# A change to a kernel

A Trainium2 kernel in Tile. Each change is traced through the code before it is run; then its result is given, and at the end why.

## The inputs

From the reference program:

~~~python
D_MODEL = 1024
BATCH = 1
SEQ = 1024
DEPTH = 2
DEC_BATCH = 8
DEC_SEQ = 1
PAST_LEN = 8192
PAGE_SIZE = 128
N_META = 16
N_MIXERS = 2
N_SSD_LAYERS = (DEPTH + 1) // 2
N_LRU_LAYERS = DEPTH // 2
CONV_WIDTH = 4
EPS = 1e-6
SSD_EXPAND = 2
D_INNER = SSD_EXPAND * D_MODEL
SSD_HEAD_DIM = 64
SSD_HEADS = D_INNER // SSD_HEAD_DIM
SSD_GROUPS = 8
SSD_HPG = SSD_HEADS // SSD_GROUPS
SSD_STATE = 128
SSD_CHUNK = 128
SSD_CONV_DIM = D_INNER + 2 * SSD_GROUPS * SSD_STATE
SSD_IN_DIM = D_INNER + SSD_CONV_DIM + SSD_HEADS
D_RNN = D_MODEL
LRU_BLOCKS = 8
LRU_BLOCK_W = D_RNN // LRU_BLOCKS
LRU_C = 8.0
D_FF = 4 * D_MODEL
kernel_name = "hybrid_ssd_rglru_decode_step"
~~~

The reference program's inputs, by name, type and shape:

~~~text
x_prompt: float32 [1, 1024, 1024]
x_sample: float32 [8, 1, 1024]
state_ssd_conv: float32 [1, 8, 3, 4096]
state_ssd_h: float32 [1, 8, 32, 64, 128]
state_lru_conv: float32 [1, 8, 3, 1024]
state_lru_h: float32 [1, 8, 1024]
meta_tokens: float32 [16, 1024]
norm_mix_pre: float32 [2, 1024]
norm_mix_post: float32 [2, 1024]
norm_ffn_pre: float32 [2, 1024]
norm_ffn_post: float32 [2, 1024]
ssd_w_in: float32 [1, 1024, 6176]
ssd_conv_w: float32 [1, 4, 4096]
ssd_conv_b: float32 [1, 4096]
ssd_dt_bias: float32 [1, 32]
ssd_a_log: float32 [1, 32]
ssd_d: float32 [1, 32]
ssd_norm: float32 [1, 2048]
ssd_w_out: float32 [1, 2048, 1024]
lru_w_in: float32 [1, 1024, 2048]
lru_b_in: float32 [1, 2048]
lru_conv_w: float32 [1, 4, 1024]
lru_conv_b: float32 [1, 1024]
lru_w_a: float32 [1, 8, 128, 128]
lru_b_a: float32 [1, 1024]
lru_w_x: float32 [1, 8, 128, 128]
lru_b_x: float32 [1, 1024]
lru_lambda: float32 [1, 1024]
lru_w_out: float32 [1, 1024, 1024]
lru_b_out: float32 [1, 1024]
ffn_w1: float32 [2, 1024, 4096]
ffn_w2: float32 [2, 4096, 1024]
~~~

## The kernel

This version passes the check below. Parts that the changes do not touch are left out, as marked.

~~~python
from contextlib import ExitStack
import numpy as np
import concourse.bass as bass
import concourse.tile as tile
from concourse import mybir
from concourse._compat import with_exitstack
from concourse.masks import make_identity
F32 = mybir.dt.float32
F16 = mybir.dt.float16
I32 = mybir.dt.int32
AF = mybir.ActivationFunctionType
OP = mybir.AluOpType
AX = mybir.AxisListType
PSUM = bass.MemoryType.PSUM
DRAM = bass.MemoryType.DRAM
RED = bass.bass_isa.ReduceOp
EXPSET = "natural_log_exp_and_others"
P = 128
D = 1024
KT = 8
NB = 8
NMETA = 16
SEQ = 1024
# ... lines 24 to 29 stand in the diff
SW = 256
EXPMASK = 0x7F800000
# ... lines 32 to 36 left out
_o = 0
for _n, _w in SMALL:
# ... lines 39 to 44 stand in the diff
    def tile(self, shape, dt, name=None):
        n = 1
        for x in shape[1:]:
            n *= x
        for f in self.free:
            t, o = f
            if o + n <= t.shape[-1]:
                f[1] = o + n
                v = t[:shape[0], o:o + n]
                return v if len(shape) == 2 else v.rearrange("p (a b) -> p a b", a=shape[1])
        raise ValueError("no room")
# ... lines 56 to 83 left out
class Body:
# ... lines 85 to 97 left out
    def tab(self, *args, **kw):
        if self.last_tab is None or self.nc.scalar.hold:
            self.last_tab = self.nc.scalar.activation(*args, **kw)
        else:
            with self.tc.issue_after(self.last_tab.ins):
                self.last_tab = self.nc.scalar.activation(*args, **kw)
# ... lines 104 to 109 left out
    def setup(self):
# ... lines 111 to 113 left out
        self.upool = ctx.enter_context(tc.tile_pool(name="u", bufs=1))
        self.ws = ctx.enter_context(tc.tile_pool(name="ws", bufs=2))
        self.wh = ctx.enter_context(tc.tile_pool(name="wh", bufs=5))
        self.dram = ctx.enter_context(tc.tile_pool(name="dram", bufs=1, space=DRAM))
        self.psp = ctx.enter_context(tc.tile_pool(name="ps", bufs=1, space=PSUM))
        c = self.const
        self.table(EXPSET)
        sm = c.tile([P, NSMALL], F32, name="sm")
        nc.sync.dma_start(sm, self.a["small"])
        self.sm = sm
        self.v = {n: sm[:, o:o + w] for n, (o, w) in SOFF.items()}
        self.ident = c.tile([P, P], F32, name="ident")
# ... lines 126 to 150 left out
                                    sg[:, i:i + 1], None, op0=OP.mult)
        self.ngs = c.tile([P, 16], F32, name="ngs")
# ... lines 153 to 163 stand in the diff
        sp += x(0) + [(a["w_dt"], "a", 32)]
        for g in range(G - 1):
            sp += x(g + 1) + z(g)
        sp += z(G - 1) + [(a["w_ssd_out"][s], "a") for s in range(8)]
# ... lines 168 to 184 left out
    def mm(self):
        t = self.mmtags[self.mmi % len(self.mmtags)]
        self.mmi += 1
        return self.psp.tile([P, 512], F32, tag=t, name="mm")
# ... lines 189 to 197 left out
    def load_strip(self, src, cols=SW):
        st = self.ws.tile([P, KT * cols], F32, tag="ws", name="ws")
# ... lines 200 to 206 left out
        inv = ty.tile([P, 1], F32, tag="winv", name="winv", bufs=8)
# ... lines 208 to 221 left out
    def wconv(self, st, kind, cols=SW):
        nc, ty = self.nc, self.tiny
        w = self.wh.tile([P, 2, KT * cols], F16, tag="wh", name="wh") if kind != "g" else None
# ... lines 225 to 248 left out
        s, inv, gb = self.strip_scale(rm)
# ... lines 250 to 258 left out
        def load(src, kind, cols=SW):
# ... lines 260 to 294 left out
        self.nc.vector.tensor_tensor(t, inv, ainv, op=OP.mult)
        return t
    def bundle(self, ps, w, m, act, c, kts=range(KT), first=True, last=True):
        nc = self.nc
        n = 3 * len(kts)
        i = 0
        for k in kts:
            whi = w[:, 0, k, m * P:(m + 1) * P]
            wlo = w[:, 1, k, m * P:(m + 1) * P]
            ahi, alo = act(k, c)
            for l, r in ((whi, ahi), (whi, alo), (wlo, ahi)):
# ... lines 306 to 319 stand in the diff
        r = pool.tile([P, CW], F32, tag="rstd", name="rstd", bufs=2)[:, :w]
        self.tab(r, ps[:, :w], AF.Ln, bias=self.eps, scale=1.0 / n)
        self.tab(r, r, AF.Exp, scale=-0.5)
        return r
    def add_square(self, ss, x, first, pool):
        nc = self.nc
        if first:
            nc.scalar.activation(ss, x, AF.Square)
        else:
# ... lines 329 to 340 stand in the diff
                nc.vector.scalar_tensor_tensor(uf[:, k], x[kk], self.gps[:, 8 * i + kk:8 * i + kk + 1], r,
                                               op0=OP.mult, op1=OP.mult)
            nc.scalar.activation(hi[:, ks], uf, AF.Copy)
            nc.vector.tensor_tensor(lo[:, ks], uf, hi[:, ks], op=OP.subtract)
            yield
    def boundary(self, m, ss, xc, piece, ipost, xdst, ipre, U, pool):
        nc = self.nc
        c, lo, hi = piece
        n = hi - lo
        gp = self.v["gpost"][:, 8 * ipost:8 * ipost + 8]
        yield
        r = self.rstd(ss, D, pool, n)
# ... lines 353 to 359 stand in the diff
                    nc.gpsimd.tensor_tensor(m[:, k], m[:, k], r, op=OP.mult)
                    nc.gpsimd.tensor_tensor(xc[:, k], xc[:, k], m[:, k], op=OP.add)
                else:
                    nc.vector.scalar_tensor_tensor(m[:, k], m[:, k], gp[:, k:k + 1], r, op0=OP.mult, op1=OP.mult)
                    nc.vector.tensor_tensor(xc[:, k], xc[:, k], m[:, k], op=OP.add)
                if k % 2:
                    nc.sync.dma_start(dst[:, k - 1:k + 1], xc[:, k - 1:k + 1])
# ... lines 367 to 384 stand in the diff
        pool = self.bnd
# ... lines 386 to 394 stand in the diff
            if c == 2:
                self.ahead = 2
            if lo:
                xc = pool.tile([P, 4, CW], F32, tag="uf", name="xc").rearrange("p k c -> p (k c)")
                xc = xc[:, :KT * n].rearrange("p (k c) -> p k c", k=KT)
            else:
                xc = pool.tile([P, KT, CW], F32, tag="xc", name="xc")[:, :, :n]
            nc.sync.dma_start(xc, xsrc[c].rearrange("p (k c) -> p k c", k=KT)[:, :, lo:hi])
            ss = pool.tile([P, CW], F32, tag="ss", name="ss", bufs=2)[:, :n]
            m = self.u_rows(U, c)[:, :, lo:hi]
            if pre is not None:
                pre(c, m)
            part = lambda k, c: tuple(z[:, lo:hi] for z in act(k, c))
            pss = {}
            if c == 0 and split0:
                for mm in range(KT):
                    pss[mm] = self.mm()
                    self.bundle(pss[mm][:, :n], ws[mm // 2][0], mm % 2, part, c, kts=range(split0), last=False)
                    self.tick()
            for mm in range(KT):
                w, inv = ws[mm // 2]
                if mm in pss:
                    ps = pss[mm]
                    self.bundle(ps[:, :n], w, mm % 2, part, c, kts=range(split0, KT), first=False)
                else:
                    ps = self.mm()
                    self.bundle(ps[:, :n], w, mm % 2, part, c)
                evac(piece, mm, ps[:, :n], inv, m[:, mm])
                self.add_square(ss, m[:, mm], mm == 0, pool)
                self.tick()
            self.lanes.append(self.boundary(m, ss, xc, piece, ipost, xdst[c], ipre, U, pool))
# ... lines 426 to 428 left out
    def first_phase(self, strips, act, evac):
        for cc in ((0, 1), (2,)):
# ... lines 431 to 434 left out
                self.drain()
            for s, w in enumerate(strips):
# ... lines 437 to 444 stand in the diff
        nc, tc = self.nc, self.tc
        a, v = self.a, self.v
# ... lines 447 to 454 stand in the diff
                self.rows, self.tmp = rows, tmp
                self.conv = {}
                self.zt = {}
                px = self.start(U)
                dtt = Carve([rows.tile([P, 2, T], F32, tag="yf", name="dtt", bufs=2)
                             .rearrange("p t c -> p (t c)") for _ in range(2)])
                dtp = self.dt_phase(U, dts, dtt, self.wneed())
# ... lines 462 to 464 left out
                for _ in px:
# ... lines 466 to 508 left out
        with tc.tile_pool(name="hb", bufs=1, reuse_waits="tile") as hb:
            self.half_b(hb)
        ysctx.close()
    def start_x(self, c):
        rows = self.rows
        room = None
        if c == 1:
            x = [rows.tile([P, E + 3], F32, tag="conv", name="xc", bufs=8)[:, :3 * CW] for _ in range(3)]
        else:
            nm, n = ("z", 1) if c else ("yf", 2)
            x = [rows.tile([P, 2, T], F32, tag=nm, name="xc", bufs=n).rearrange("p t c -> p (t c)")]
            if c:
                x.append(rows.tile([P, E + 3], F32, tag="pre", name="xc", bufs=2)[:, :2 * CW])
            else:
# ... lines 523 to 529 stand in the diff
            n = min(t.shape[1], KT - len(out))
# ... lines 531 to 542 stand in the diff
            else:
# ... lines 544 to 552 stand in the diff
                nc.vector.scalar_tensor_tensor(ufs[h][:, k], x[kk], self.gps[:, kk:kk + 1], r, op0=OP.mult, op1=OP.mult)
        yield
        for h in range(2):
            ks = slice(4 * h, 4 * h + 4)
            nc.scalar.activation(U[:, 0, ks, cs], ufs[h], AF.Copy)
        yield
        for h, eng in enumerate((nc.gpsimd if c == 0 else nc.vector, nc.vector)):
            ks = slice(4 * h, 4 * h + 4)
            eng.tensor_tensor(U[:, 1, ks, cs], ufs[h], U[:, 0, ks, cs], op=OP.subtract)
        yield
    def start(self, U):
        nc, rows, tmp, wl = self.nc, self.rows, self.tmp, self.wl
# ... lines 565 to 567 left out
        sq = [rows.tile([P, E + 3], F32, tag=t, name="sq", bufs=n) for t, n in (("conv", 8), ("pre", 2))]
        sq = [t[:, i * CW:(i + 1) * CW] for t in sq for i in range(3)]
        sq.append(tmp.tile([P, CW], F32, tag="gsq", name="sq", bufs=2))
        uf = tmp.tile([P, 2, 8, 128], F32, tag="h0", name="uf").rearrange("p t b n -> p (t b n)")[:, :4 * CW]
        ufs = [uf.rearrange("p (k c) -> p k c", k=4), room]
# ... lines 573 to 582 left out
    def dt_phase(self, U, dts, dtt, w):
        nc, v = self.nc, self.v
        w, inv, _ = w
        inv = self.undo(inv, self.ginv[:, 0:1])
        ps = self.mm()
# ... lines 588 to 612 left out
        cs = dts.tile([P, 9, 32], F32, name="cs")
# ... lines 614 to 641 left out
        for q, (src, nm) in enumerate(((dt[:8, 9], "dtfm"), (dec, "decfm"))):
            nc.tensor.transpose(fps[:32, 8 * q:8 * q + 8], src, self.ident[:8, :8])
            hb = dtt.tile([32, 16, 8], F32, name=f"hb{q}")
# ... lines 645 to 650 left out
        self.dt, self.cs, self.ncs, self.ecd, self.es, self.dtd = dt, cs, ncs, ecd, es, dtd
    def softplus(self, out, x, pool, n, parts=1):
# ... lines 653 to 655 left out
        self.tab(e, e, AF.Exp, scale=-1.0)
        w = n // parts
        ps = [tuple(t[:, i * w:(i + 1) * w] for t in (out, x, e, d, z)) for i in range(parts)]
        for _, _, e, d, z in ps:
            nc.vector.tensor_scalar(d, e, 2.0, None, op0=OP.add)
        for _, _, e, d, z in ps:
            nc.vector.reciprocal(d, d)
        for _, _, e, d, z in ps:
            nc.vector.tensor_tensor(e, e, d, op=OP.mult)
        for _, _, e, d, z in ps:
            nc.vector.tensor_tensor(z, e, e, op=OP.mult)
        yield
        for _, _, e, d, z in ps:
            nc.vector.tensor_scalar(d, z, 2.0 / 17, None, op0=OP.mult)
        for c in (15, 13, 11, 9, 7, 5, 3, 1):
            for _, _, e, d, z in ps:
                nc.vector.scalar_tensor_tensor(d, d, 2.0 / c, z if c > 1 else e, op0=OP.add, op1=OP.mult)
        for o, x, e, d, z in ps:
            nc.vector.scalar_tensor_tensor(o, x, 0.0, d, op0=OP.max, op1=OP.add)
    def evac_ext(self, pre, ps, c, inv, bias=0.0):
        nc = self.nc
        if c == 0:
            dst = pre[:, 0:32].rearrange("p (b s) -> p b s", s=4)[:, :, 3]
# ... lines 679 to 685 stand in the diff
        nc = self.nc
        nc.scalar.activation(out, pre[:, 3:3 + E], AF.Identity, scale=w4[:, 3:4], bias=b1)
        for k in range(3):
            nc.vector.scalar_tensor_tensor(out, pre[:, k:k + E], w4[:, k:k + 1], out, op0=OP.mult, op1=OP.add)
        nc.gpsimd.tensor_copy(cvo[:, 0:3], pre[:, 1072:1075])
        nc.gpsimd.tensor_copy(cvo[:, 3:27].rearrange("p (b s) -> p b s", s=3),
                              pre[:, 0:32].rearrange("p (b s) -> p b s", s=4)[:, :, 1:4])
    def new_pre(self, state, tag="pre", bufs=2):
        nc = self.nc
        pre = self.rows.tile([P, E + 3], F32, tag=tag, name="pre", bufs=bufs)
        nc.gpsimd.tensor_copy(pre[:, 0:32].rearrange("p (b s) -> p b s", s=4)[:, :, 0:3],
                              state.rearrange("p (b s) -> p b s", s=3))
        nc.gpsimd.memset(pre[:, 32:35], 0.0)
        return pre
    def proj_x(self, g, start=False):
        nc, v = self.nc, self.v
        if start:
            st = self.yspool.tile([P, 4 * T], F16, tag="ysp", name="cst0").bitcast(F32)[:, :96]
# ... lines 704 to 709 left out
        def tile(j, pre):
            out = self.rows.tile([P, E + 3], F32, tag="conv", name="conv", bufs=8)[:, :E]
            rows.append(out)
            ti = 4 * g + j
            self.conv_tile(pre, out, v["cw"][:, 4 * ti:4 * ti + 4], v["cb"][:, ti:ti + 1], cvo[:, j])
            if j == 3:
                nc.gpsimd.dma_start(self.a["ssd_conv_o"][g], cvo)
        def strip():
            w, inv, _ = self.wneed()
            return w, self.undo(inv, self.ginv[:, 0:1])
        if start:
            pres = [self.new_pre(st[:, j], "conv", 8) for j in range(4)]
            yield
            ws = []
            for c in range(3):
                for j in range(4):
                    if c == 0 and j % 2 == 0:
# ... lines 727 to 733 stand in the diff
                        self.tick()
                    yield
        else:
            for s in range(2):
                w, inv = strip()
                for m in range(2):
                    j = 2 * s + m
# ... lines 741 to 747 stand in the diff
                        self.tick()
                        yield
        self.conv[g] = rows
    def silu_x(self, g):
# ... lines 752 to 758 stand in the diff
        self.zt[g] = z
        w, inv, _ = self.wneed()
        inv = self.undo(inv, self.ginv[:, 0:1])
# ... lines 762 to 769 stand in the diff
        if g + 1 < G:
            yield from self.proj_x(g + 1)
            yield from self.proj_z(g)
        else:
            yield from self.proj_z(g)
            yield from self.half_a()
    def ssd_group(self, g):
        nc, v, psp, tmp = self.nc, self.v, self.psp, self.tmp
        x0, x1, Bf, Cf = self.conv.pop(g)
        xs = (x0, x1)
        yf = self.rows.tile([P, 2, T], F32, tag="yf", name="yf", bufs=2)
        self.yfs[g] = yf
        hs = slice(4 * g, 4 * g + 4)
        ident, tri = self.ident, self.tri
        S = {}
# ... lines 785 to 792 left out
        def pe_a(i, cb):
            Q, tt, es, _ = dims(i)
            tp = psp.tile([P, 512], F32, tag="tp", name="tp")
# ... lines 796 to 799 left out
        def spread(i):
            Q, tt, es, _ = dims(i)
            L = tmp.tile([P, 4, 128], F32, tag="L", name="L", bufs=2)
# ... lines 803 to 805 left out
        def ew_a(i, tp, cb):
            Q, tt, es, _ = dims(i)
            xdt = tmp.tile([P, 4, 64], F32, tag="xdt", name="xdt", bufs=2)
            xdd = tmp.tile([P, 4, 64], F32, tag="xdd", name="xdd", bufs=2)
            L = S.pop(("L", i))
# ... lines 811 to 824 left out
        def pe_b(i):
            Q, tt, es, _ = dims(i)
            xdt, xdd, L, Bt = S.pop(i)
# ... lines 828 to 835 left out
        def ew_b(i, st, yo):
            Q, tt, es, _ = dims(i)
            hn = tmp.tile([P, 4, 64], F32, tag="hst", name="hst", bufs=2)
            yt = tmp.tile([P, 256], F32, tag="yt", name="yt", bufs=2)
# ... lines 840 to 842 left out
            else:
                nc.gpsimd.tensor_tensor(hn, hst[0], self.ecd[:, tt, hs, None].to_broadcast([P, 4, 64]), op=OP.mult)
                nc.vector.tensor_tensor(fl(hn), fl(hn), st[:, :256], op=OP.add)
                nc.vector.tensor_tensor(yt.rearrange("p (h d) -> p h d", h=4),
                                        yo[:, :256].rearrange("p (h d) -> p h d", h=4),
                                        self.es[:, tt, hs, None].to_broadcast([P, 4, 64]), op=OP.mult)
                nc.vector.tensor_tensor(yt, yt, yo[:, 256:], op=OP.add)
            hst[0] = hn
            S["y", i] = yt
        def pe_c(i, cb):
            Q = dims(i)[0]
            yt = S.pop(("y", i))
            for t in range(2):
                nc.tensor.transpose(cb[:, 128 + 128 * t:128 + 128 * t + Q], yt[:Q, 128 * t:128 * t + 128],
                                    ident[:Q, :Q])
        def ew_c(i, cb):
            Q, tt, es, c0 = dims(i)
# ... lines 860 to 865 stand in the diff
            nc.gpsimd.tensor_tensor(hv, hv, dv[:, :, None].to_broadcast([P, 16, 128]), op=OP.mult)
            xd = tmp.tile([P, 2, 8], F32, tag="xds", name="xds")
            for t in range(2):
                nc.vector.tensor_tensor(xd[:, t], xs[t][:, 0:32:4], self.dtfm[:, 2 * g + t], op=OP.mult)
# ... lines 870 to 885 stand in the diff
                    nc.vector.scalar_tensor_tensor(Bb, h0[:, t, b], 1.0, Cb, op0=OP.mult, op1=OP.mult,
                                                   accum_out=ys[:, t, b:b + 1])
            if b2 == 3:
                nc.gpsimd.dma_start(self.a["ssd_h_s"][g], h0)
        def sample_c():
            for t in range(2):
                nc.vector.scalar_tensor_tensor(yf[:, t, 0:8], xs[t][:, 0:32:4],
                                               v["dsk"][:, 2 * g + t:2 * g + t + 1], S["ys"][:, t],
                                               op0=OP.mult, op1=OP.add)
        n = 9
        spread(0)
        for i in range(n + 2):
            if i + 1 < n:
# ... lines 899 to 906 stand in the diff
            if i < n:
# ... lines 908 to 911 left out
                ew_b(i - 1, *rb)
# ... lines 913 to 918 stand in the diff
            if i == 8:
                sample_c()
            yield
        nc.gpsimd.dma_start(self.a["ssd_h_p"][g], hst[0])
    def group_norm(self, g):
# ... lines 924 to 943 stand in the diff
            nc.scalar.activation(ysp[:, :, 0, cs], yf[:, :, cs], AF.Copy)
            nc.vector.tensor_tensor(ysp[:, :, 1, cs], yf[:, :, cs], ysp[:, :, 0, cs], op=OP.subtract)
        if g < G - 1:
# ... lines 947 to 968 stand in the diff
        nc = self.nc
# ... lines 970 to 981 stand in the diff
            ws.append((w, self.undo(inv, self.ginv[:, 4:5])))
        def pre(c, m):
# ... lines 984 to 990 stand in the diff
        ctx = ExitStack()
        fp = ctx.enter_context(tc.tile_pool(name=f"ffn{l}", bufs=1, reuse_waits="tile"))
        acc = fp.tile([P, 3, KT, CW], F32, tag="acc", name="acc")
        for b in range(4):
# ... lines 995 to 1006 stand in the diff
                s0 = 3
            for s in range(s0, 4):
                w = self.wneed()
# ... lines 1010 to 1017 stand in the diff
                for s in range(4):
                    w, inv, _ = self.wneed()
# ... lines 1020 to 1031 stand in the diff
                def evac2(piece, mm, ps, inv, o):
                    c, lo, hi = piece
                    nc.vector.scalar_tensor_tensor(o, ps, inv, acc[:, c, mm, lo:hi], op0=OP.mult, op1=OP.add)
                ws = [self.wneed()[:2] for _ in range(4)]
# ... lines 1036 to 1042 stand in the diff
    def lru(self):
        nc, tc, ty = self.nc, self.tc, self.tiny
        a, v = self.a, self.v
        sctx = ExitStack()
        sm = sctx.enter_context(tc.tile_pool(name="lsm", bufs=1, reuse_waits="tile"))
        lc = sm.tile([P, 8, 9], F32, name="lhout")
        cst = sm.tile([P, 8, 24], F32, name="lcst")
        nc.sync.dma_start(cst, a["lru_cst"])
        cvo = sm.tile([P, 8, 27], F32, name="lcvo")
        one = lambda n, w=1: sm.tile([P, w], F32, name=n)
        spn, ngl, a8, n8, mx = (one(n, 8) for n in ("spn", "ngl", "a8", "n8", "mx"))
        nc.vector.tensor_scalar(ngl, v["lam"], -1.0, None, op0=OP.mult)
        for _ in self.softplus(spn, ngl, sm, 8):
            pass
# ... lines 1057 to 1063 stand in the diff
        xr, pres = {}, {}
        def xr_evac(s, w, m, c, ps):
            j = 2 * s + m
            if j not in pres:
                pres[j] = self.new_pre(cst[:, j], "xr", 8) if s < 3 else self.new_pre(cst[:, j])
            self.evac_ext(pres[j], ps, c, w[1], v["lbin"][:, j:j + 1])
            if c == 2:
                out = lp.tile([P, E + 3], F32, tag="xr", name="xr", bufs=8)[:, :E]
                self.conv_tile(pres[j], out, v["lcw"][:, 4 * j:4 * j + 4], v["lcb"][:, j:j + 1], cvo[:, j])
                nc.vector.tensor_reduce(mx[:, j:j + 1], out, axis=AX.X, op=OP.max, apply_absolute_value=True)
                xr[j] = out
        def strip():
            w, inv, _ = self.wneed()
# ... lines 1077 to 1079 left out
        lq = pctx.enter_context(tc.tile_pool(name="lpair", bufs=1, reuse_waits="tile"))
        hdone = set()
        def pair_lane():
            gw = E // 4
            for p2 in range(4):
# ... lines 1085 to 1101 left out
                    th = lq.tile([P, E], F32, tag="rt", name="rt", bufs=2)
# ... lines 1103 to 1116 left out
                for j in js:
# ... lines 1118 to 1120 left out
                    nc.vector.tensor_tensor_scan(h[:, 32:], av[:, 32:], bt[:, 32:], 0.0, op0=OP.mult, op1=OP.add)
                    hs = h[:, 0:32:4]
                    nc.vector.tensor_tensor(hs, av[:, 0:32:4], v["lh0"][:, 8 * j:8 * j + 8], op=OP.mult)
                    nc.vector.tensor_tensor(hs, hs, bt[:, 0:32:4], op=OP.add)
# ... lines 1125 to 1127 left out
                hdone.add(p2)
        self.lanes.append(pair_lane())
        w = strip()
# ... lines 1131 to 1138 stand in the diff
        nc.vector.tensor_reduce(bx[:, 0:1], mx, axis=AX.X, op=OP.max)
        nc.vector.tensor_reduce(bx[:, 1:2], v["lh0"], axis=AX.X, op=OP.max, apply_absolute_value=True)
# ... lines 1141 to 1143 left out
        nc.vector.scalar_tensor_tensor(hb, gx[:, 0:1], 32.3, gx[:, 1:2], op0=OP.mult, op1=OP.add)
        nc.vector.tensor_scalar(yb, gx[:, 2:3], self.gbound[:, 2:3], 32.0, op0=OP.mult, op1=OP.mult)
        nc.vector.tensor_tensor(yb, yb, gx[:, 3:4], op=OP.add)
        nc.vector.tensor_tensor(yb, yb, hb, op=OP.mult)
        nc.vector.tensor_scalar(yb, yb, 1.01, None, op0=OP.mult)
        sy, py = self.pow2(yb, 1, sm, "y")
        yinv = one("yinv")
        nc.vector.tensor_scalar(yinv, py, 2.0 ** -14, None, op0=OP.mult)
        def y_lane(p2):
# ... lines 1153 to 1155 left out
            for j in js:
                gt = Y[:, j].bitcast(F32).rearrange("p s c -> p (s c)")
                self.tab(gt, gt, AF.Gelu_apprx_tanh)
            yield
# ... lines 1160 to 1169 stand in the diff
        for s in range(4):
            w = strip()
            for m in range(2):
                j = 2 * s + m
# ... lines 1174 to 1181 stand in the diff
        self.drain()
        nc.gpsimd.dma_start(a["lru_h_o"], lc)
        pctx.close()
# ... lines 1185 to 1191 stand in the diff
        for s in range(4):
            w, inv, _ = self.wneed()
            ws.append((w, self.undo(inv, yinv)))
        self.last_phase(ws, yact, 2, self.xd[1], self.xd[2], 3, evac2, split0=6)
# ... lines 1196 to 1204 left out
def _strips(w, ns):
    k, n = w.shape
    return np.ascontiguousarray(w.reshape(k // P, P, ns, n // ns).transpose(2, 1, 0, 3).reshape(ns, P, -1))
def _fm(x):
    n = x.shape[-1] // P
    return np.moveaxis(x.reshape(x.shape[:-1] + (n, P)), (-1, -2), (0, 1))
# ... lines 1211 to 1218 stand in the diff
        idx += list(range(xo, xo + 256)) + list(range(bo, bo + 128)) + list(range(co, co + 128))
        idx += list(range(256 * g, 256 * g + 256))
# ... lines 1221 to 1224 left out
    for g in range(G):
# ... lines 1226 to 1228 left out
    o["w_ssd_out"] = np.concatenate([_strips(wo[:1024], 4), _strips(wo[1024:], 4)], 0)
    o["w_lru_in"] = np.concatenate([_strips(i["lru_w_in"][0][:, 1024:], 4), _strips(i["lru_w_in"][0][:, :1024], 4)], 0)
    o["w_lru_out"] = _strips(i["lru_w_out"][0], 4)
    o["w_ab"] = np.ascontiguousarray(np.stack([i["lru_w_a"][0].transpose(1, 0, 2), i["lru_w_x"][0].transpose(1, 0, 2)], 2))
# ... lines 1233 to 1238 left out
    h0 = i["state_ssd_h"][0].reshape(NB, G, 2, P, P)
    o["ssd_h0"] = np.ascontiguousarray(h0.transpose(1, 3, 2, 0, 4))
    bc = lambda x: np.broadcast_to(x, (P, x.size))
    pre = [i["norm_mix_pre"][0], i["norm_ffn_pre"][0], i["norm_mix_pre"][1], i["norm_ffn_pre"][1]]
    post = [i["norm_mix_post"][0], i["norm_ffn_post"][0], i["norm_mix_post"][1], i["norm_ffn_post"][1]]
    lb = i["lru_b_in"][0]
    parts = dict(gpre=np.concatenate([_fm(x) for x in pre], 1), gpost=np.concatenate([_fm(x) for x in post], 1),
                 ng=_fm(i["ssd_norm"][0]), cw=_fm(i["ssd_conv_w"][0][:, cidx]), cb=_fm(i["ssd_conv_b"][0][cidx]),
                 dsk=_fm(np.repeat(i["ssd_d"][0], 64)), dtb=bc(i["ssd_dt_bias"][0]), alog=bc(i["ssd_a_log"][0]),
                 lcw=_fm(i["lru_conv_w"][0]), lcb=_fm(i["lru_conv_b"][0]),
                 lbin=_fm(np.concatenate([lb[1024:], lb[:1024]])), lba=_fm(i["lru_b_a"][0]), lbx=_fm(i["lru_b_x"][0]),
                 lam=_fm(i["lru_lambda"][0]), lbout=_fm(i["lru_b_out"][0]), lh0=_fm(i["state_lru_h"][0]),
                 hpair=(np.arange(P)[:, None] // 2 == np.arange(16)).astype(f),
# ... lines 1252 to 1262 stand in the diff
        s = c[:, :, 3:27].reshape(P, n, 8, 3).transpose(2, 3, 1, 0).reshape(8, 3, n * P)
        return p, s
    c = r["ssd_conv_o"]
    tiles = [c[g, :, j] for j in (0, 1) for g in range(G)]
    order = [c[g, :, j] for g in range(G) for j in (0, 1)] + [c[g, :, 2] for g in range(G)] + [c[g, :, 3] for g in range(G)]
    sp, ss = conv_out(np.stack(order, 1))
    lp, ls = conv_out(r["lru_conv_o"])
    hp = r["ssd_h_p"].reshape(G, P, 4, 64).transpose(0, 2, 3, 1).reshape(1, 1, 32, 64, P)
    hs = r["ssd_h_s"].reshape(G, P, 2, 8, P).transpose(3, 0, 2, 1, 4).reshape(1, 8, 32, 64, P)
    lh = r["lru_h_o"].transpose(2, 1, 0).reshape(9, D)
    out = (y_p, y_s, sp[None, None], hp, lp[None, None], lh[None, 0:1], ss[None], hs, ls[None], lh[None, 1:9])
    return tuple(np.ascontiguousarray(x) for x in out)
# ... lines 1275 to 1288 left out
~~~

## The check

Each version is built for the chip and then run in the instruction-level simulator with its race detector on. The run must end, and the outputs must be finite and agree with the reference within bounds. A version can fail by a data race, a semaphore race, a deadlock, NaN or inf, wrong values, a read of memory that it has not written, or a refusal by the build. The simulator fills memory that was never written with NaN and refuses most reads of bytes that still belong to an earlier tile. Tile gives a tile its slot at its first write; tiles of one tag take their slots in the order in which the code first writes them, while other ready work may be reordered; a deadlock over slots is found when the kernel is built.

## Change 1, to the kernel above

~~~diff
--- before.py
+++ after.py
@@ -24,6 +24,8 @@
 NTOK = NMETA + SEQ
 T = 1050
 CW = 350
+NV = 1048
+WC = (350, 350, 348)
 E = 1072
 G = 8
 EPS = 1e-6
@@ -39,6 +41,8 @@
     SOFF[_n] = (_o, _w)
     _o += _w
 NSMALL = _o
+def cols(c):
+    return slice(c * CW, c * CW + WC[c])
 class Carve:
     def __init__(self, tiles):
         self.free = [[t, 0] for t in tiles]
@@ -153,11 +157,13 @@
         nc.vector.tensor_scalar(self.ngs, self.v["ng"], sg[:, 4:5], None, op0=OP.mult)
         self.gmx = c.tile([P, 4], F32, name="gmx")
         self.ngate = 0
-        self.xd = [self.dram.tile([3, P, KT * CW], F32, name=f"xd{i}") for i in range(3)]
-        self.yd = [self.dram.tile([P, 4 * T], F16, name=f"yd{i}") for i in range(G)]
+        self.xd = [[self.dram.tile([P, KT * w], F32, name=f"xd{i}{c}") for c, w in enumerate(WC)] for i in range(3)]
+        self.yd = [self.dram.tile([P, 4 * NV], F16, name=f"yd{i}") for i in range(G)]
         self.csd = self.dram.tile([288, P], F32, name="csd")
-        self.mad = self.dram.tile([3, P, KT * CW], F32, name="mad")
+        self.bcd = [self.dram.tile([8, 2, P], F32, name=f"bcd{i}") for i in range(2)]
+        self.mad = [self.dram.tile([P, KT * w], F32, name=f"mad{c}") for c, w in enumerate(WC)]
         a = self.a
+        self.xT = [a["x01"][0], a["x01"][1], a["x2"]]
         sp = []
         x = lambda g: [(a["w_ssd_in"][3 * g + s], "a" if g + s else "d") for s in range(2)]
         z = lambda g: [(a["w_ssd_in"][3 * g + 2], "a")]
@@ -306,14 +312,14 @@
                 nc.tensor.matmul(ps, l, r, start=first and i == 0, stop=last and i == n - 1)
                 i += 1
     def act_of(self, U):
-        return lambda k, c: (U[:, c, k, 0], U[:, c, k, 1])
+        return lambda k, c: (U[:, c, k, 0, :WC[c]], U[:, c, k, 1, :WC[c]])
     def new_u(self):
         U = self.upool.tile([P, 3, KT, 2, CW], F16, tag="u", name="U")
         self.uact = self.act_of(U)
         return U
     def u_rows(self, U, c):
         return U[:, c].bitcast(F32).rearrange("p k s c -> p k (s c)")
-    def rstd(self, sumsq, n, pool, w=CW):
+    def rstd(self, sumsq, n, pool, w):
         nc = self.nc
         ps = self.mm()
         nc.tensor.matmul(ps[:, :w], self.ones, sumsq, start=True, stop=True)
@@ -329,12 +335,13 @@
             t = pool.tile([P, CW], F32, tag="sqt", name="sqt", bufs=2)[:, :x.shape[-1]]
             nc.scalar.activation(t, x, AF.Square)
             nc.vector.tensor_tensor(ss, ss, t, op=OP.add)
-    def normed(self, x, ss, i, hi, lo, pool, tile=None):
-        nc = self.nc
-        r = self.rstd(ss, D, pool)
+    def normed(self, x, ss, i, hi, lo, pool):
+        nc = self.nc
+        n = hi.shape[-1]
+        r = self.rstd(ss, D, pool, n)
         yield
         for h in range(2):
-            uf = tile() if tile else pool.tile([P, 4, CW], F32, tag="uf", name="uf")
+            uf = pool.tile([P, 4, CW], F32, tag="uf", name="uf")[:, :, :n]
             ks = slice(4 * h, 4 * h + 4)
             for k in range(4):
                 kk = 4 * h + k
@@ -353,7 +360,7 @@
         yield
         if ipre is None:
             dst = xdst.rearrange("p (k c) -> p k c", k=KT)[:, :, lo:hi]
-            nv = KT if hi < CW else 6
+            nv = KT if hi < WC[c] else 6
             for k in range(KT):
                 if k >= nv:
                     nc.scalar.activation(m[:, k], m[:, k], AF.Copy, scale=gp[:, k:k + 1])
@@ -367,18 +374,18 @@
                 if k == 3:
                     yield
             return
-        ss2 = pool.tile([P, CW], F32, tag="ss", name="ss", bufs=2)
+        ss2 = pool.tile([P, CW], F32, tag="ss", name="ss", bufs=2)[:, :n]
         for k in range(KT):
             nc.vector.scalar_tensor_tensor(m[:, k], m[:, k], gp[:, k:k + 1], r, op0=OP.mult, op1=OP.mult)
             nc.vector.tensor_tensor(xc[:, k], xc[:, k], m[:, k], op=OP.add)
             self.add_square(ss2, xc[:, k], k == 0, pool)
             if k == 3:
                 yield
-        nc.gpsimd.dma_start(xdst, xc.rearrange("p k c -> p (k c)"))
-        yield
-        yield
-        yield
-        yield from self.normed([xc[:, k] for k in range(KT)], ss2, ipre, U[:, c, :, 0], U[:, c, :, 1], pool)
+        nc.gpsimd.dma_start(xdst.rearrange("p (k c) -> p k c", k=KT), xc)
+        yield
+        yield
+        yield
+        yield from self.normed([xc[:, k] for k in range(KT)], ss2, ipre, U[:, c, :, 0, :n], U[:, c, :, 1, :n], pool)
         self.udone.add(c)
     def last_phase(self, ws, act, ipost, xsrc, xdst, ipre, evac, pre=None, split0=None):
         nc = self.nc
@@ -386,9 +393,9 @@
         U = self.new_u()
         self.ahead = 1
         self.udone = set()
-        pieces = [(0, 0, CW), (1, 0, CW), (2, 0, CW)]
+        pieces = [(c, 0, WC[c]) for c in range(3)]
         if ipre is None:
-            pieces[2:] = [(2, 0, 224), (2, 224, CW)]
+            pieces[2:] = [(2, 0, 224), (2, 224, WC[2])]
         for piece in pieces:
             c, lo, hi = piece
             n = hi - lo
@@ -437,8 +444,8 @@
                 for m in range(2):
                     for c in cc:
                         ps = self.mm()
-                        self.bundle(ps[:, :CW], w[0], m, act, c)
-                        evac(s, w, m, c, ps[:, :CW])
+                        self.bundle(ps[:, :WC[c]], w[0], m, act, c)
+                        evac(s, w, m, c, ps[:, :WC[c]])
                         self.tick()
         self.bndctx.close()
     def ssd(self):
@@ -447,8 +454,8 @@
         alltags = self.mmtags = ["mm0", "mm1", "mm2", "tp", "mm3", "cb", "yo", "st"]
         ysctx = ExitStack()
         self.yspool = ysctx.enter_context(tc.tile_pool(name="yspool", bufs=1))
-        U = self.upool.tile([P, 2, KT, T], F16, tag="u", name="U")
-        self.uact = lambda k, c: (U[:, 0, k, c * CW:(c + 1) * CW], U[:, 1, k, c * CW:(c + 1) * CW])
+        U = self.upool.tile([P, 2, KT, NV], F16, tag="u", name="U")
+        self.uact = lambda k, c: (U[:, 0, k, cols(c)], U[:, 1, k, cols(c)])
         with tc.tile_pool(name="dts", bufs=1) as dts:
             with tc.tile_pool(name="rows", bufs=1, reuse_waits="tile") as rows, \
                     tc.tile_pool(name="tmp", bufs=1, reuse_waits="tile") as tmp:
@@ -523,7 +530,7 @@
                 t = rows.tile([P, 2, T], F32, tag=nm, name="xc", bufs=n).rearrange("p t c -> p (t c)")
                 x.append(t[:, :2 * CW])
                 room = t[:, 2 * CW:].rearrange("p (k c) -> p k c", c=CW)
-        src = self.a["xT"][c].rearrange("p (k c) -> p k c", k=KT)
+        src = self.xT[c].rearrange("p (k c) -> p k c", k=KT)
         out = []
         for t in x:
             t = t.rearrange("p (k c) -> p k c", c=CW)
@@ -531,12 +538,15 @@
             h = (n + 1) // 2 if c == 0 else n
             for o in range(0, n, h):
                 e = min(o + h, n)
-                self.nc.sync.dma_start(t[:, o:e], src[:, len(out) + o:len(out) + e])
-            out += [t[:, k] for k in range(n)]
+                self.nc.sync.dma_start(t[:, o:e, :WC[c]], src[:, len(out) + o:len(out) + e])
+            out += [t[:, k, :WC[c]] for k in range(n)]
         return out, room
     def start_norm(self, U, c, x, sq, ufs):
         nc, tmp = self.nc, self.tmp
-        ss = tmp.tile([P, 4, 128], F32, tag="L", name="ss", bufs=2).rearrange("p h d -> p (h d)")[:, :CW]
+        w = WC[c]
+        sq = [t[:, :w] for t in sq]
+        ufs = [t[:, :, :w] for t in ufs]
+        ss = tmp.tile([P, 4, 128], F32, tag="L", name="ss", bufs=2).rearrange("p h d -> p (h d)")[:, :w]
         for k in range(KT):
             if k == 0:
                 nc.scalar.activation(ss, x[0], AF.Square)
@@ -544,9 +554,9 @@
                 nc.scalar.activation(sq[k - 1], x[k], AF.Square)
                 (nc.gpsimd if c else nc.vector).tensor_tensor(ss, ss, sq[k - 1], op=OP.add)
         yield
-        r = self.rstd(ss, D, tmp)
-        yield
-        cs = slice(c * CW, (c + 1) * CW)
+        r = self.rstd(ss, D, tmp, w)
+        yield
+        cs = cols(c)
         for h in range(2):
             for k in range(4):
                 kk = 4 * h + k
@@ -679,7 +689,7 @@
             nc.scalar.activation(dst, ps[:, 0:8], AF.Identity, scale=inv, bias=bias)
             nc.scalar.activation(pre[:, 35:35 + 342], ps[:, 8:350], AF.Identity, scale=inv, bias=bias)
         else:
-            n = 350 if c == 1 else 348
+            n = WC[c]
             o = c * CW + 27
             nc.scalar.activation(pre[:, o:o + n], ps[:, :n], AF.Identity, scale=inv, bias=bias)
     def conv_tile(self, pre, out, w4, b1, cvo):
@@ -727,7 +737,7 @@
                         ws.append(strip())
                     w, inv = ws[j // 2]
                     ps = self.mm()
-                    self.bundle(ps[:, :CW], w, j % 2, self.uact, c)
+                    self.bundle(ps[:, :WC[c]], w, j % 2, self.uact, c)
                     self.evac_ext(pres[j], ps, c, inv)
                     if c == 2:
                         tile(j, pres[j])
@@ -741,7 +751,7 @@
                     pre = self.new_pre(st[:, j])
                     for c in range(3):
                         ps = self.mm()
-                        self.bundle(ps[:, :CW], w, m, self.uact, c)
+                        self.bundle(ps[:, :WC[c]], w, m, self.uact, c)
                         self.evac_ext(pre, ps, c, inv)
                         if c == 2:
                             tile(j, pre)
@@ -752,7 +762,8 @@
         for r in self.conv[g]:
             self.tab(r, r, AF.Silu)
     def silu_z(self, g):
-        self.tab(self.zt[g], self.zt[g], AF.Silu)
+        z = self.zt[g][:, :, :NV]
+        self.tab(z, z, AF.Silu)
     def proj_z(self, g):
         nc = self.nc
         z = self.rows.tile([P, 2, T], F32, tag="z", name="z", bufs=1)
@@ -762,8 +773,8 @@
         for m in range(2):
             for c in range(3):
                 ps = self.mm()
-                self.bundle(ps[:, :CW], w, m, self.uact, c)
-                nc.scalar.activation(z[:, m, c * CW:(c + 1) * CW], ps[:, :CW], AF.Copy, scale=inv)
+                self.bundle(ps[:, :WC[c]], w, m, self.uact, c)
+                nc.scalar.activation(z[:, m, cols(c)], ps[:, :WC[c]], AF.Copy, scale=inv)
                 self.tick()
                 yield
     def fill(self, g):
@@ -860,6 +871,18 @@
             for t in range(2):
                 nc.vector.scalar_tensor_tensor(yf[:, t, c0:c0 + Q], xs[t][:, es], v["dsk"][:, 2 * g + t:2 * g + t + 1],
                                                cb[:, 128 + 128 * t:128 + 128 * t + Q], op0=OP.mult, op1=OP.add)
+        def sample_bc():
+            tp = self.mm()
+            for q, src in enumerate((Bf, Cf)):
+                nc.tensor.transpose(tp[:8, 128 * q:128 * q + 128], src[:, 0:32:4], ident)
+            row = tmp.tile([8, 2, 128], F32, tag="yt", name="row", bufs=2)
+            nc.scalar.activation(row.rearrange("p q n -> p (q n)"), tp[:8, :256], AF.Copy)
+            d = self.bcd[g % 2]
+            nc.sync.dma_start(d, row)
+            bc = self.wh.tile([P, 2, KT * SW], F16, tag="wh", name="bc").rearrange("p s c -> p (s c)").bitcast(F32)
+            bc = bc[:, :2048].rearrange("p (b q n) -> p b q n", b=8, q=2)
+            nc.sync.dma_start(bc, d[None].to_broadcast([P, 8, 2, 128]))
+            S["bc"] = bc
         def sample_a():
             hv = h0.rearrange("p t b n -> p (t b) n")
             dv = self.decfm[:, 2 * g:2 * g + 2].rearrange("p t b -> p (t b)")
@@ -870,16 +893,9 @@
             S["xd"] = xd
             S["ys"] = tmp.tile([P, 2, 8], F32, tag="ys", name="ys")
         def sample_b(b2):
-            xd, ys = S["xd"], S["ys"]
-            bp = self.mm()
-            for q, src in enumerate((Bf, Cf)):
-                for bb in range(2):
-                    o = 256 * q + 128 * bb
-                    nc.tensor.transpose(bp[:, o:o + 128], src[:, 8 * b2 + 4 * bb:8 * b2 + 4 * bb + 1].to_broadcast([P, P]),
-                                        ident)
-            for bb in range(2):
-                b = 2 * b2 + bb
-                Bb, Cb = bp[:, 128 * bb:128 * bb + 128], bp[:, 256 + 128 * bb:384 + 128 * bb]
+            xd, ys, bc = S["xd"], S["ys"], S["bc"]
+            for b in (2 * b2, 2 * b2 + 1):
+                Bb, Cb = bc[:, b, 0], bc[:, b, 1]
                 for t in range(2):
                     nc.vector.scalar_tensor_tensor(h0[:, t, b], Bb, xd[:, t, b:b + 1], h0[:, t, b], op0=OP.mult, op1=OP.add)
                 for t in range(2):
@@ -899,8 +915,6 @@
                 spread(i + 1)
             cb = psp.tile([P, 512], F32, tag="cb", name="cb")
             if 0 <= i - 2 < n:
-                if i == 2:
-                    nc.gpsimd.memset(yf[:, :, 1048:1050], 0.0)
                 pe_c(i - 2, cb)
             if 0 <= i - 1 < n:
                 rb = pe_b(i - 1)
@@ -913,6 +927,7 @@
             if i < n:
                 ew_a(i, ra, cb)
             if i == 1:
+                sample_bc()
                 sample_a()
             if i in (3, 4, 5, 6):
                 sample_b(i - 3)
@@ -924,20 +939,20 @@
         nc, tmp = self.nc, self.tmp
         z = self.zt.pop(g)
         yf = self.yfs.pop(g)
-        ysp = self.yspool.tile([P, 2, 2, T], F16, tag="ysp", name="ysp", bufs=1)
+        ysp = self.yspool.tile([P, 2, 2, NV], F16, tag="ysp", name="ysp", bufs=1)
         self.ysp = ysp
         sqs = []
         for c in range(3):
-            cs = slice(c * CW, (c + 1) * CW)
+            cs = cols(c)
             nc.vector.tensor_tensor(yf[:, :, cs], yf[:, :, cs], z[:, :, cs], op=OP.mult)
-            sq = [tmp.tile([P, CW], F32, tag="gsq", name="gsq", bufs=2) for _ in range(2)]
+            sq = [tmp.tile([P, CW], F32, tag="gsq", name="gsq", bufs=2)[:, :WC[c]] for _ in range(2)]
             for t in range(2):
                 nc.scalar.activation(sq[t], yf[:, t, cs], AF.Square)
             nc.gpsimd.tensor_tensor(sq[0], sq[0], sq[1], op=OP.add)
             yield
             yield
             yield
-            r = self.rstd(sq[0], 256, tmp)
+            r = self.rstd(sq[0], 256, tmp, WC[c])
             for t in range(2):
                 nc.vector.scalar_tensor_tensor(yf[:, t, cs], yf[:, t, cs], self.ngs[:, 2 * g + t:2 * g + t + 1], r,
                                                op0=OP.mult, op1=OP.mult)
@@ -947,22 +962,22 @@
             nc.gpsimd.dma_start(self.yd[g], ysp.rearrange("p t s c -> p (t s c)"))
     def half_a(self):
         nc = self.nc
-        yA = self.upool.tile([P, 4, 2, 2, T], F16, tag="u", name="yA")
+        yA = self.upool.tile([P, 4, 2, 2, NV], F16, tag="u", name="yA")
         for g in range(4):
             nc.sync.dma_start(yA[:, g].rearrange("p t s c -> p (t s c)"), self.yd[g])
-        act = lambda k, c: (yA[:, k // 2, k % 2, 0, c * CW:(c + 1) * CW], yA[:, k // 2, k % 2, 1, c * CW:(c + 1) * CW])
+        act = lambda k, c: (yA[:, k // 2, k % 2, 0, cols(c)], yA[:, k // 2, k % 2, 1, cols(c)])
         for s in range(4):
             w, inv, _ = self.wneed()
             inv = self.undo(inv, self.ginv[:, 4:5])
             for m in range(2):
                 for c in range(3):
                     ps = self.mm()
-                    self.bundle(ps[:, :CW], w, m, act, c)
+                    self.bundle(ps[:, :WC[c]], w, m, act, c)
                     ev = self.tmp.tile([P, 4, 128], F32, tag="L", name="ev", bufs=2)
-                    ev = ev.rearrange("p h d -> p (h d)")[:, :CW]
-                    nc.scalar.activation(ev, ps[:, :CW], AF.Copy, scale=inv)
+                    ev = ev.rearrange("p h d -> p (h d)")[:, :WC[c]]
+                    nc.scalar.activation(ev, ps[:, :WC[c]], AF.Copy, scale=inv)
                     mm = 2 * s + m
-                    nc.gpsimd.dma_start(self.mad[c, :, mm * CW:(mm + 1) * CW], ev)
+                    nc.gpsimd.dma_start(self.mad[c][:, mm * WC[c]:(mm + 1) * WC[c]], ev)
                     self.tick()
                     yield
     def half_b(self, hb):
@@ -970,12 +985,12 @@
         yrow = {}
         for k in range(8, 14):
             g, t = divmod(k, 2)
-            r = hb.tile([P, 2, T], F16, tag="yB", name="yB", bufs=6)
+            r = hb.tile([P, 2, NV], F16, tag="yB", name="yB", bufs=6)
             nc.sync.dma_start(r, self.yd[g].rearrange("p (t s c) -> p t s c", t=2, s=2)[:, t])
             yrow[k - 8] = (r[:, 0], r[:, 1])
         for t in range(2):
             yrow[6 + t] = (self.ysp[:, t, 0], self.ysp[:, t, 1])
-        act = lambda k, c: tuple(z[:, c * CW:(c + 1) * CW] for z in yrow[k])
+        act = lambda k, c: tuple(z[:, cols(c)] for z in yrow[k])
         ws = []
         for s in range(4):
             w, inv, _ = self.wneed()
@@ -984,7 +999,7 @@
             nc.sync.dma_start(m, self.mad[c].rearrange("p (k c) -> p k c", k=KT))
         def evac(piece, mm, ps, inv, o):
             nc.vector.scalar_tensor_tensor(o, ps, inv, o, op0=OP.mult, op1=OP.add)
-        self.last_phase(ws, act, 0, self.a["xT"], self.xd[0], 1, evac, pre)
+        self.last_phase(ws, act, 0, self.xT, self.xd[0], 1, evac, pre)
     def ffn(self, l):
         nc, tc, ty = self.nc, self.tc, self.tiny
         act = self.uact
@@ -995,12 +1010,12 @@
             H = fp.tile([P, 3, KT, 2, CW], F16, tag="H", name="H")
             def evac(s, w, m, c, ps):
                 k = 2 * s + m
-                r = fp.tile([P, CW], F32, tag="r", name="r", bufs=2)
+                r = fp.tile([P, CW], F32, tag="r", name="r", bufs=2)[:, :WC[c]]
                 nc.scalar.activation(r, ps, AF.Relu, scale=w[2])
-                h = fp.tile([P, CW], F32, tag="h", name="h", bufs=2)
+                h = fp.tile([P, CW], F32, tag="h", name="h", bufs=2)[:, :WC[c]]
                 nc.vector.tensor_tensor(h, r, r, op=OP.mult)
-                nc.scalar.activation(H[:, c, k, 0], r, AF.Square)
-                nc.vector.tensor_tensor(H[:, c, k, 1], h, H[:, c, k, 0], op=OP.subtract)
+                nc.scalar.activation(H[:, c, k, 0, :WC[c]], r, AF.Square)
+                nc.vector.tensor_tensor(H[:, c, k, 1, :WC[c]], h, H[:, c, k, 0, :WC[c]], op=OP.subtract)
             s0 = 0
             if b == 0:
                 self.first_phase([self.wneed() for _ in range(3)], act, evac)
@@ -1010,8 +1025,8 @@
                 for m in range(2):
                     for c in range(3):
                         ps = self.mm()
-                        self.bundle(ps[:, :CW], w[0], m, act, c)
-                        evac(s, w, m, c, ps[:, :CW])
+                        self.bundle(ps[:, :WC[c]], w[0], m, act, c)
+                        evac(s, w, m, c, ps[:, :WC[c]])
                         self.tick()
             hact = self.act_of(H)
             if b < 3:
@@ -1020,12 +1035,12 @@
                     for m in range(2):
                         for c in range(3):
                             ps = self.mm()
-                            self.bundle(ps[:, :CW], w, m, hact, c)
-                            o = acc[:, c, 2 * s + m]
+                            self.bundle(ps[:, :WC[c]], w, m, hact, c)
+                            o = acc[:, c, 2 * s + m, :WC[c]]
                             if b == 0:
-                                nc.scalar.activation(o, ps[:, :CW], AF.Copy, scale=inv)
+                                nc.scalar.activation(o, ps[:, :WC[c]], AF.Copy, scale=inv)
                             else:
-                                nc.vector.scalar_tensor_tensor(o, ps[:, :CW], inv, o, op0=OP.mult, op1=OP.add)
+                                nc.vector.scalar_tensor_tensor(o, ps[:, :WC[c]], inv, o, op0=OP.mult, op1=OP.add)
                             self.tick()
             else:
                 self.open_bnd()
@@ -1036,7 +1051,7 @@
                 if l == 0:
                     self.last_phase(ws, hact, 1, self.xd[0], self.xd[1], 2, evac2)
                 else:
-                    self.last_phase(ws, hact, 3, self.xd[2], self.a["yT"], None, evac2)
+                    self.last_phase(ws, hact, 3, self.xd[2], [self.a["y01"][0], self.a["y01"][1], self.a["y2"]], None, evac2)
                     self.drain()
                     self.bndctx.close()
         ctx.close()
@@ -1057,7 +1072,7 @@
         nc.vector.tensor_scalar(a8, spn, 8.0, None, op0=OP.mult)
         nc.vector.tensor_scalar(n8, spn, -8.0, None, op0=OP.mult)
         act = self.uact
-        Y = sm.tile([P, KT, 2, T], F16, name="Y")
+        Y = sm.tile([P, KT, 2, NV], F16, name="Y")
         xctx = ExitStack()
         lp = xctx.enter_context(tc.tile_pool(name="lrow", bufs=1, reuse_waits="tile"))
         self.rows = lp
@@ -1131,8 +1146,8 @@
         for m in range(2):
             for c in range(3):
                 ps = self.mm()
-                self.bundle(ps[:, :CW], w[0], m, act, c)
-                xr_evac(3, w, m, c, ps[:, :CW])
+                self.bundle(ps[:, :WC[c]], w[0], m, act, c)
+                xr_evac(3, w, m, c, ps[:, :WC[c]])
                 self.tick()
         nc.gpsimd.dma_start(a["lru_conv_o"], cvo)
         bx, gx, hb, yb = one("bx", 4), one("gx", 4), one("hbd"), one("yb")
@@ -1160,10 +1175,9 @@
             for j in js:
                 h = xr[j]
                 gt = Y[:, j].bitcast(F32).rearrange("p s c -> p (s c)")
-                y = lq.tile([P, T], F32, tag="rt", name="y", bufs=2)
+                y = lq.tile([P, NV], F32, tag="rt", name="y", bufs=2)
                 nc.vector.scalar_tensor_tensor(y[:, 0:8], h[:, 0:32:4], sy, gt[:, 0:8], op0=OP.mult, op1=OP.mult)
-                nc.vector.scalar_tensor_tensor(y[:, 8:1048], h[:, 32:], sy, gt[:, 8:1048], op0=OP.mult, op1=OP.mult)
-                nc.gpsimd.memset(y[:, 1048:1050], 0.0)
+                nc.vector.scalar_tensor_tensor(y[:, 8:], h[:, 32:], sy, gt[:, 8:], op0=OP.mult, op1=OP.mult)
                 nc.scalar.activation(Y[:, j, 0], y, AF.Copy)
                 nc.vector.tensor_tensor(Y[:, j, 1], y, Y[:, j, 0], op=OP.subtract)
                 yield
@@ -1174,8 +1188,8 @@
                 gt = Y[:, j].bitcast(F32).rearrange("p s c -> p (s c)")
                 for c in range(3):
                     ps = self.mm()
-                    self.bundle(ps[:, :CW], w[0], m, act, c)
-                    nc.scalar.activation(gt[:, c * CW:(c + 1) * CW], ps[:, :CW], AF.Identity, scale=w[1],
+                    self.bundle(ps[:, :WC[c]], w[0], m, act, c)
+                    nc.scalar.activation(gt[:, cols(c)], ps[:, :WC[c]], AF.Identity, scale=w[1],
                                          bias=v["lbin"][:, 8 + j:9 + j])
                     self.tick()
             self.lanes.append(y_lane(s))
@@ -1185,7 +1199,7 @@
         xctx.close()
         self.table(EXPSET)
         self.open_bnd()
-        yact = lambda k, c: (Y[:, k, 0, c * CW:(c + 1) * CW], Y[:, k, 1, c * CW:(c + 1) * CW])
+        yact = lambda k, c: (Y[:, k, 0, cols(c)], Y[:, k, 1, cols(c)])
         def evac2(piece, mm, ps, inv, o):
             nc.scalar.activation(o, ps, AF.Identity, scale=inv, bias=v["lbout"][:, mm:mm + 1])
         ws = []
@@ -1211,8 +1225,10 @@
 def _layout(i):
     f = np.float32
     o = {}
-    xt = np.concatenate([i["x_sample"][:, 0], i["meta_tokens"], i["x_prompt"][0], np.zeros((2, D), f)], 0)
-    o["xT"] = np.ascontiguousarray(xt.reshape(3, CW, KT, P).transpose(0, 3, 2, 1)).reshape(3, P, KT * CW)
+    xt = np.concatenate([i["x_sample"][:, 0], i["meta_tokens"], i["x_prompt"][0]], 0)
+    xt = xt.reshape(NV, KT, P).transpose(2, 1, 0)
+    xs = [np.ascontiguousarray(xt[:, :, cols(c)]).reshape(P, KT * WC[c]) for c in range(3)]
+    o["x01"], o["x2"] = np.stack(xs[:2], 0), xs[2]
     idx = []
     for g in range(G):
         xo, bo, co = 2048 + 256 * g, 4096 + 128 * g, 5120 + 128 * g
@@ -1252,11 +1268,12 @@
                  hpar=(np.arange(P)[:, None] % 2 == np.arange(P) // 64).astype(f))
     o["small"] = np.ascontiguousarray(np.concatenate([parts[n].reshape(P, w) for n, w in SMALL], 1))
     return o
-OUTS = dict(yT=(3, P, KT * CW), ssd_conv_o=(G, P, 4, 27), ssd_h_p=(G, P, 4, 64), ssd_h_s=(G, P, 2, 8, P),
+OUTS = dict(y01=(2, P, KT * CW), y2=(P, KT * WC[2]), ssd_conv_o=(G, P, 4, 27), ssd_h_p=(G, P, 4, 64), ssd_h_s=(G, P, 2, 8, P),
             lru_conv_o=(P, 8, 27), lru_h_o=(P, 8, 9))
 def _unlayout(r):
-    y = r["yT"].reshape(3, P, KT, CW).transpose(0, 3, 2, 1).reshape(T, D)
-    y_s, y_p = y[0:8].reshape(NB, 1, D), y[24:1048].reshape(1, SEQ, D)
+    y = [t.reshape(P, KT, -1).transpose(2, 1, 0).reshape(-1, D) for t in (r["y01"][0], r["y01"][1], r["y2"])]
+    y = np.concatenate(y, 0)
+    y_s, y_p = y[0:8].reshape(NB, 1, D), y[24:].reshape(1, SEQ, D)
     def conv_out(c):
         n = c.shape[1]
         p = c[:, :, 0:3].transpose(2, 1, 0).reshape(3, n * P)
~~~

### Trace

1. The hunks, in order.
 - Constants `NV = 1048`, `WC = (350, 350, 348)` and helper `cols(c)`.
 - DRAM tiles: `xd`, `mad` become lists per chunk, `yd` shrinks to 4*NV, `bcd0/1` are new; `self.xT` is a list of three inputs.
 - `act_of`, `rstd` (its `w` loses the default), `normed` (loses `tile`, takes `n` from `hi`), `boundary`, `last_phase`, `first_phase`: widths from WC.
 - `ssd`: U is [P,2,KT,NV]. `start_x`, `start_norm`: DMA and operands cut to WC.
 - `evac_ext`, `proj_x`, `proj_z`, `silu_z`: widths.
 - `ssd_group`: new `sample_bc` (an mm bank, a `yt` slot, `bcd`, a `wh` slot); `sample_b` reads `bc`; the yf memset of 1048:1050 goes.
 - `group_norm`, `half_a`, `half_b`, `ffn`, `lru`: widths; the y memset goes.
 - Host: `x01`, `x2`, `y01`, `y2` in and out.

2. Chunk arithmetic. `cols(0)` = 0:350, `cols(1)` = 350:700, `cols(2)` = 700:1048. The sum is 1048 = 8 samples + 16 meta + 1024 prompt. `xt.reshape(NV, KT, P).transpose(2, 1, 0)` is [P,8,1048]; the cuts are [P,2800], [P,2800], [P,2784], matching `KT * WC[c]`. The output transposes back to (c, KT, P), so a row's element is k*128+p; `y[24:]` has 1024 rows. The host layout agrees.

3. Does any read still reach a column 1048 or 1049 that nobody writes now?
 - z: written by `z[:, m, cols(c)]` for c = 0..2, so 0:1048; `silu_z` reads `[:, :, :NV]`; `group_norm` reads `z[:, :, cs]` with `cs = cols(c)`.
 - yf: samples fill 0:8 and `ew_c` fills from `c0` over the 1040 others; reads are `yf[:, :, cs]`, ending at 1048.
 - ysp is declared NV wide and all of it is written before the `yd` DMA. `cst0` on the same tag is 4*T wide, so the slot stays at the larger size.
 - Y as F32: [2, 524] words per partition row, flattened 2 x 524 = 1048. Writes by `gt[:, cols(c)]` cover it; `gt[:, 8:]` and `h[:, 32:]` are both 1040 wide (E = 1072). `y` is written 0:8 and 8:1048.
 Each removed memset has lost its reader.

4. Per-chunk tiles that stay CW wide: U, H, `acc`, `xc`, `uf`.
 - H is written at `:WC[c]` and read through `act_of`, which slices `:WC[c]`.
 - `m = self.u_rows(U, c)[:, :, lo:hi]` for c = 2 is words 0:348 of a 350-word row. `normed` later writes halves 0:348 and 350:698 of the same row; its source is `xc`, not `m`, so the overlay destroys nothing still to be read there, and `m` is last read in the k loop before it.
 - `xc` at c = 2 is `[:, :, :n]` and no longer flattens; the store was changed to `xdst.rearrange(...)` against the 3-D `xc`, both [P,8,348].
 - Final FFN: pieces (2,0,224) and (2,224,348), n = 124; the overlay for lo != 0 takes 8*124 = 992 of 1400 words.
 - `nv = KT if hi < WC[c] else 6`: hi = 224 gives 8; hi = 348 or 350 gives 6, the intended split.

5. `rstd` without a default: the printed calls are `start_norm` (w), `normed` (n), `boundary` (n), `group_norm` (WC[c]). All pass a width. The printed `normed` call passes no `tile`.

6. `start_x` and `start_norm`. For c = 2 the tiles hold k rows of 350 and the DMA writes `t[:, o:e, :WC[c]]`; operands are `t[:, k, :WC[c]]`. `sq` has 3 + 3 + 1 = 7 entries, enough for k = 1..7. `ufs` entries are sliced `[:, :, :w]`; `room` is [P,4,350], so shapes match `U[:, 0, ks, cs]` = [P,4,348]. How `start` carries `room` from c = 0 to the rest is in omitted lines; the earlier `ufs[h][:, k]` indexing had the same need of a real tile.

7. `sample_bc` on TensorE. `src[:, 0:32:4]` is [128,8], the identity [128,128], the output `tp[:8, 128*q:...]` is [8,128]. Are these the right columns? The old block took column 8*b2 + 4*bb = 4*(2*b2+bb) = 4b, so row b is sample b. Both transposes share a bank; the second may clear has_written bits of the first, but the Trainium skill says only bits are cleared, not data, and nothing accumulates. The copy to `row` covers [8,256], all written.

8. `row` on tag `yt`, 2 slots of 1024 bytes per partition; `row` is 2*128*4 = 1024. At i = 1 `ew_b(0)` takes one slot (yt0), `row` the other. At i = 2 `pe_c(0)` reads yt0, then `ew_b(1)` takes whichever slot is free, yt0's or `row`'s. At i = 3 `ew_b(2)` again takes a free slot; `row`'s is free once the DMA to `bcd` has read it. That DMA depends on nothing later. No cycle.

9. DRAM bounce. `nc.sync.dma_start(d, row)` writes [8,2,128]; then `d[None].to_broadcast([P, 8, 2, 128])` reads it. The Trainium skill warns that two DMAs on one queue are not ordered and that the second must wait for the first's completion semaphore. `d` is a pool tile of `self.dram`, so the read-after-write and, at g+2, the write-after-read are tracked and get waits. A repeating source is allowed by the skill; the destination names each element once.

10. `bc` size: [P,2,2048] F16 = 8192 bytes = 2048 words = 8*2*128. `bc[:, :2048]` is the whole tile; index `[:, b, 0]` is B, `[:, b, 1]` is C, as q enumerates (Bf, Cf).

11. Can `bc` deadlock on `wh` (5 slots)? The look-ahead behind `wneed` is in omitted lines. `bc` waits until one of the five slots is free. If strips still in use hold them all, their remaining matmuls are in `proj_x(g+1)`, `proj_z(g)` or `half_a`; these need, among others, mm banks, `conv`/`pre`/`z` slots, an `L` slot for `ev`, the `u` slot for `yA` and yd of groups 0..3, none of which waits for `bc` of group g. A later strip that takes `bc`'s slot waits for `sample_b(3)` at i = 6, whose inputs are `bc`, h0, `xd`; no strip converted after `bc` feeds it. A group draws three strips, or five at g = 7 with `half_a`. The printed lines show no cycle, only delay.

12. `sample_b` on VectorE. Both tensor inputs are now in SBUF, starting at partition 0, so the quadrant hazard does not arise. The first t loop reads Bb for t = 0 and 1; only then does the second loop overwrite Bb as scratch output while reading h0 and Cb. Bb of sample b is not read after that. Same-engine order of read after write is Tile's to guard.

13. Legality elsewhere: `half_a` stores `self.mad[c][:, mm*WC[c]:...]`, at most 2784 for c = 2, and `pre` reads [P,8,348] into `m` of the same shape. Tile sizes shrink or share existing slots, so no SBUF growth. DRAM names `xd{i}{c}`, `mad{c}`, `bcd{i}` are distinct. `a["x2"]` and `a["y2"]` are rearranged unindexed; how `a` is built is omitted.

14. Weighing. The riskiest new access is the broadcast read of `bcd` into a `wh` slot; it is closed by `d = self.bcd[g % 2]` being a tracked tile and by steps 8 and 11. The unwritten-tail suspicion closes with the readers listed in step 3, which stop at `cols(c)` or `NV`. What remains is the unseen `wneed` look-ahead. The forecast is that the version passes.

Verdict before the run: it passes the check (chance of passing: 80 in 100).

### Result

The version passed the check.

## Why change 1 passed

A near version read memory that it had not written, or went out of bounds:

~~~text
RuntimeError: Attempt to read data for sbuf tensor z_1852 (id: 199) accessed memory that's partially uninitialized
~~~

From that version to this one:

~~~diff
--- before.py
+++ after.py
@@ -763,5 +763,6 @@
             self.tab(r, r, AF.Silu)
     def silu_z(self, g):
-        self.tab(self.zt[g], self.zt[g], AF.Silu)
+        z = self.zt[g][:, :, :NV]
+        self.tab(z, z, AF.Silu)
     def proj_z(self, g):
         nc = self.nc
~~~

The row tiles `z` and `yf` kept `T` = 1050 columns and lost the writer of columns 1048 and 1049, so any reader still taking the whole row would fail. The tile `z` is the sharpest case: it is still `self.rows.tile([P, 2, T], F32, tag="z", ...)`, while `proj_z` now writes `z[:, m, cols(c)]`, which ends at 700 + 348 = 1048.

In the passing version `silu_z` first cuts `z = self.zt[g][:, :, :NV]`, and `group_norm` reads only `z[:, :, cs]` with `cs = cols(c)`. The near version differs solely in activating `self.zt[g]` whole. The message names `z_1852` as "partially uninitialized", which fits the two columns at the end of each of its two rows. The simulator's rule that unwritten bytes may as a rule not be read comes from the check and the message.

The other new risk is the DRAM bounce in `sample_bc`. The DMA page says two DMAs on one queue are not ordered and the later must wait for the earlier one's semaphore. Here `d = self.bcd[g % 2]` is a tile of `self.dram`, so Tile can see the dependency between writing `row` and the broadcast read. The pass with the race detector on agrees with that.

The trace in hindsight. Step 3 decided it: it listed what `proj_z` writes and what `silu_z` and `group_norm` read, and so closed the very read at which the near version fails.

Some closures rested on left-out lines: step 3 on `dims` for the 1040 columns of yf that `ew_c` fills, step 6 on how `start` passes `room`, step 11 on the look-ahead behind `wneed`, step 13 on how `a` is built. Step 9 took Tile's tracking of the DRAM tile as given.

The pass settles these doubts for the build and the simulator, including the possible `wh` slot cycle; it settles nothing about the chip.

To carry over. When a change trims the columns written in a tile that keeps its old width, list every reader of that tile, whole-tile in-place activations included, and check that each stops where the last write ends.
